# A change to a kernel

A Trainium2 kernel in raw Bass. Each change is traced through the code before it is run; then its result is given, and at the end why.

## The inputs

From the reference program:

~~~python
D_MODEL = 1024
BATCH = 1
SEQ = 512
DEPTH = 1
HEAD_DIM = 64
N_SB = 4
N_MOBA = 4
N_FOX = 4
N_DSA = 4
BRANCH_W = 4 * HEAD_DIM
N_BRANCH = 4
Q_BLOCK = 128
MOBA_BLOCK = 256
MOBA_TOPK = 3
MOBA_Q_CHUNK = 32
DSA_TOPK = 256
IDX_HEADS = 8
IDX_DIM = 32
T5_BUCKETS = 32
T5_MAX_DIST = 128
D_FF = 2816
CONV_W = 3
RMS_EPS = 1e-6
NEG_BIG = -1e30
IN_SIZES = (
    [BRANCH_W] * 3
    + [BRANCH_W] * 3
    + [BRANCH_W] * 3 + [N_FOX]
    + [BRANCH_W, HEAD_DIM, HEAD_DIM]
    + [IDX_HEADS * IDX_DIM, IDX_DIM, IDX_HEADS]
)
P_IN = int(sum(IN_SIZES))
IN_SPLITS = tuple(int(v) for v in np.cumsum(IN_SIZES)[:-1])
DEPTH_2 = 2
MIX_WIDTH = D_MODEL
N_GROUPS = 4
GROUP_WIDTH = MIX_WIDTH // N_GROUPS
EPS = 1e-6
ROPE_THETA = 10000.0
MLA_HEADS = 4
MLA_NOPE = 64
MLA_ROPE = 32
MLA_V = GROUP_WIDTH // MLA_HEADS
MLA_Q_LORA = 256
MLA_KV_LORA = 128
ATTN_BLOCK = 128
SG_HEADS = 4
SG_CHUNK = 128
SG_HALF = GROUP_WIDTH
HG_HEADS = 4
HG_KEY = 128
HG_VAL = GROUP_WIDTH // HG_HEADS
RET_QK = 64
def setup_inputs(seed=0):
    out = dict(first_inputs(seed))
    for name, value in second_inputs(seed + 1).items():
        if name != "x":
            out[name + "_2"] = value
    return out
def setup_inputs(seed=0):
    import zlib
    import numpy as np
    out = dict(_drawn_inputs(seed))
    spreads = {}
    factors = {}
    for name, (base, spread) in spreads.items():
        noise = np.random.default_rng([zlib.crc32(name.encode()), seed]).standard_normal(out[name].shape)
        drawn = base * np.exp(spread * noise) if base else spread * noise
        out[name] = __import__('jax').numpy.asarray(drawn.astype(out[name].dtype))
    for name, factor in factors.items():
        out[name] = (out[name] * factor).astype(out[name].dtype)
    return out
~~~

## The kernel

This version passes the check below. Parts that the changes do not touch are left out, as marked.

~~~python
import itertools
from contextlib import ExitStack
import numpy as np
import concourse.bass as bass
from concourse import mybir
F32 = mybir.dt.float32
F32R = mybir.dt.float32r
BF16 = mybir.dt.bfloat16
U8 = mybir.dt.uint8
I32 = mybir.dt.int32
ACT = mybir.ActivationFunctionType
ALU = mybir.AluOpType
AX = mybir.AxisListType
P = 128
S = 512
TT = S // P
D = 1024
DC = D // P
FF = 2816
FC = FF // P
HD = 64
NH = 4
# ... lines 23 to 25 left out
NEG = -2.0 ** 100
# ... lines 27 to 31 left out
MLA_D = 96
TWO_PI = 2.0 * float(np.pi)
LEVELS = [64, 32, 16, 8, 4]
QUAD, DIAGONAL = len(LEVELS), len(LEVELS) + 1
UNIT_LEVELS = len(LEVELS) + 2
A_COLS = dict(sbq=0, sbk=256, sbv=512, mbq=768, mbk=1024, mbv=1280, fxq=1536, fxk=1792, fxv=2048,
# ... lines 38 to 44 stand in the diff
LATENT = 100
A_ROWS = dict(mix=0, ffn=8, fin1=16, fin2=24, conv_b=32)
A_NROWS = 32 + 2 * FC
L_ROWS = dict(ffn1=0, mix=8, q=16, kv=18, sg=19, lb=21, hg=25, ret=27, ffn2=29, ple=37)
# ... lines 49 to 68 left out
def t5_bucket(n):
    n = np.maximum(n, 0)
    large = 16 + (np.log(np.maximum(n, 1) / 16.0) / np.log(8.0) * 16).astype(np.int64)
    return np.where(n < 16, n, np.minimum(large, 31))
def constants():
# ... lines 74 to 90 left out
    cols[:, 1] = np.where(p % 64 < 32, -1.0, 1.0)
    cols[:, 2] = inv32[p % 16]
    cols[:, 3] = np.where(p % 32 < 16, -1.0, 1.0)
    c["cols"] = cols
    headsel = np.zeros((P, 2, P))
    for h in range(NH):
        headsel[h, h // 2, (h % 2) * 64:(h % 2) * 64 + 64] = 1.0
    c["headsel"] = headsel.reshape(P, -1)
    return {k: np.asarray(v, np.float32) for k, v in c.items()}
# ... lines 100 to 111 stand in the diff
    lev = [(p[None, :] // m % 2 == 1) & (p[:, None] // m == p[None, :] // m - 1) for m in LEVELS]
    lev.append((p[:, None] // 4 == p[None, :] // 4) & (p[:, None] < p[None, :]))
    lev.append(p[:, None] == p[None, :])
    return np.concatenate(lev, 1).astype(np.float32)
RET = dict(within=(0, NH * P), query=(NH * P, 2 * P), key=((NH + 2) * P, NH), chunk=((NH + 2) * P + NH, 2),
# ... lines 117 to 124 left out
    key = [np.exp((P - 1 - p).astype(f32) * g) for g in lg]
# ... lines 126 to 145 left out
    def up(self, *what):
        self.n += self.unit
        if what:
            self.same(*what)
        return self.sem, self.unit
    def same(self, *what):
        assert what not in self.book.marks, what
        self.book.marks[what] = (self.name, self.n)
class Engine(Count):
    def at(self, *what):
        known = self.book.known
        if known is None:
            return self.sem, 1
        name, n = known.marks[what]
        return self.book.sems[name], n
    def last(self):
        return self.sem, self.n
def program(nc, x, out, k, scratch, book):
# ... lines 164 to 168 left out
    levels = sb("levels", [P, UNIT_LEVELS * P], U8)
# ... lines 170 to 178 left out
    rcol = sb("rcol", [P, TT])
# ... lines 180 to 182 left out
    xh, xl = sb("xh", [P, DC, S], F32R), sb("xl", [P, DC, S], F32R)
# ... lines 184 to 188 left out
    sb("between", [P, 40])
# ... lines 190 to 193 left out
    nrm = sb("nrm", [P, 3, S])
# ... lines 195 to 198 left out
    def area(n, at=None):
        if at is not None:
            spot[0] = at
        a = spot[0]
        spot[0] += n
        assert spot[0] <= ARENA, spot[0]
        return arena[:, a:a + n]
    def chunks(a, n=2):
        return a.rearrange("p (c t) -> p c t", c=n)
    gained = [(ar[:, 4096 + c * S:4608 + c * S], ar[:, a:a + S])
              for c, a in enumerate([0, S] + [22784 + j * S for j in range(DC - 2)])]
    squared = [area(S, a) for a in [1024 + j * S for j in range(6)] + [18208, 18720]]
    renormed = [area(S, a) for a in (19232, 20544, 21056)]
    xraw = area(4096, 8192).rearrange("p (i d) -> p i d", i=TT)
    rows_a = area(P)
    rows_c = area(3 * P).rearrange("p (j q) -> p j q", j=3)
# ... lines 215 to 221 stand in the diff
    zlog = area(1024)
    mbq, mbk, fxq, fxk, dsq = (chunks(area(1024)) for _ in range(5))
    mbv, fxv = (area(1024).rearrange("p (i d) -> p i d", i=TT) for _ in range(2))
# ... lines 225 to 228 left out
    ixk = area(512)
    dsv = area(TT * 72).rearrange("p (i d) -> p i d", i=TT)
# ... lines 231 to 234 left out
    sel = chunks(area(1536), 3)
    top8 = area(8)
# ... lines 237 to 244 stand in the diff
    yh, yl = operand(0), operand(4096)
    mh, ml = operand(9216), operand(13312)
    def hidden_at(n, far):
        if n < 4:
            return op_hi[:, n, :], op_lo[:, n, :]
        if far and n < 12:
            return xh[:, n - 4, :], xl[:, n - 4, :]
# ... lines 252 to 316 left out
    bank = [ctx.enter_context(nc.psum_tensor(f"bank{i}", [P, S], F32)) for i in range(8)]
    SC, PT, OB = bank[4:6], bank[6], bank[7]
# ... lines 319 to 323 left out
    split = book.sems["pieces_split"]
    T = Engine(book, book.sems["tensor_done"], "tensor_done")
    V = Engine(book, book.sems["vector_done"], "vector_done")
    A = Engine(book, book.sems["scalar_done"], "scalar_done")
    Q = Engine(book, book.sems["stores"], "stores")
    used = Count(book, book.sems["pieces_used"], "pieces_used")
    used_at = Count(book, None, "piece_of_products")
# ... lines 331 to 335 left out
    spills = Count(book, book.sems["spills"], "spills", 16)
    Q.unit = 16
    pair_of = {}
    done_at = {}
    block = ctx.enter_context(nc.Block())
    ident = C("ident")
    @block.sync
    def _(sp):
        def load(dst, src, *what):
            sp.dma_start(dst, src).then_inc(*loads.up(*what))
        def rowload(dst, src, n):
            load(dst[0:n, :], src.rearrange("(c q) -> c q", q=P))
        def piece(*parts):
            s = load_at.n % 2
            for dst, src in parts:
                if load_at.n >= 2:
                    sp.wait_ge(split, 2 * load_at.n - 2)
                sp.dma_start(dst(raw[:, s, :]), src).then_inc(landed[s], 16)
# ... lines 354 to 378 left out
        def row(dst, src, n, *what):
            sp.dma_start(dst[0:n, :], src.rearrange("(c q) -> c q", q=P)).then_inc(*row_loads.up(*what))
# ... lines 381 to 383 left out
        sp.dma_start(rows_a[0:8, :], k["norm_mix_g"][0].rearrange("(c q) -> c q", q=P)).then_inc(*first_loads.up("first"))
# ... lines 385 to 395 left out
        sp.dma_start(t5_in[0:32, :], k["t5_bias"]).then_inc(*row_loads.up())
        sp.dma_start(onehot[0:32, :], k["onehot"][0:32, :]).then_inc(*row_loads.up())
        whole(w, A_COLS["sbk"])
# ... lines 399 to 402 left out
                                ("ple_norm_2", 37, 8)):
                row(rows_l[l * L_NROWS + at:], k[name][l], n)
# ... lines 405 to 412 stand in the diff
        whole(w, A_COLS["dsk"])
        piece(some(w, A_COLS["ixk"], 40, 0), some(w, A_COLS["fxf"], NH, HD))
        for name in ("fxq", "fxk", "fxv"):
# ... lines 416 to 425 left out
        def ffn(w_gate, w_up, w_down, between=None):
# ... lines 427 to 441 left out
        up = k["w_up"][0]
# ... lines 443 to 498 left out
    def _(pool):
        for n in range(book.known.pieces if book.known else 4):
# ... lines 501 to 504 left out
            pool.tensor_scalar(wh[:, s, :], raw[:, s, :], 1.0, 0.0, ALU.mult, ALU.add).then_inc(split, 1)
            pool.wait_ge(split, 2 * n + 1)
# ... lines 507 to 509 left out
            ins.then_inc(split, 1)
    @block.tensor
    def _(pe):
        slabs = {}
        turn = [0]
        def slab_start(key, wide=False, ring=2):
            s = (turn[0] + 1) % (3 if wide else ring)
            turn[0] = s
            if s in slabs:
                pe.wait_ge(*T.at("evac", *slabs[s]))
            slabs[s] = key
            pair_of[key] = s
            return s
        def piece_split(part):
            pe.wait_ge(split, 2 * used_at.n + part)
# ... lines 525 to 527 left out
        def products(psum, cols, rhs, wait=True):
            last = len(rhs) - 1
            if wait:
                piece_split(1)
            for i, (xhi, xlo) in enumerate(rhs):
                pe.matmul(psum, cols(wh, i), xhi, start=(i == 0), stop=False)
                pe.matmul(psum, cols(wh, i), xlo, start=False, stop=False)
            if wait:
                piece_split(2)
            for i, (xhi, xlo) in enumerate(rhs):
                ins = pe.matmul(psum, cols(wl, i), xhi, start=False, stop=(i == last))
            return ins
# ... lines 540 to 542 left out
        def gemm_fm(key, rhs, ready=None, order=range(DC), wide=False, late=DC):
# ... lines 544 to 551 left out
            for at, b in steps if late < DC else ((0, 0), (0, 1)):
                if at == 0:
                    pe.wait_ge(split, 2 * used_at.n + 2 * (b if late < DC else 0) + 2)
                for i in order[at:at + late]:
                    xhi, xlo = rhs[i]
                    if b == 0:
                        pe.wait_ge(*T.at("xl", ready, i))
# ... lines 559 to 566 left out
        def gemm_half(key, rhs, b, wide=False):
# ... lines 568 to 570 left out
        def token_major(s, rhs, cols, both_parts=None, middle=None):
            last = len(rhs) - 1
            for tiles in ((0, 2), (1, 3)):
# ... lines 574 to 583 left out
                    for j, (xhi, _) in enumerate(rhs):
                        ins = pe.matmul(out[i], xhi[:, i * P:i * P + P], cols(wl, j), start=False, stop=(j == last))
# ... lines 586 to 598 stand in the diff
            pe.wait_ge(split, 2 * used_at.n + 3)
            ins = token_major(s, rhs, lambda w, j: w[:, :, j * P:j * P + P], (split, 2 * used_at.n + 4), middle)
            used.up()
            used.up("gemm", *key)
            ins.then_inc(used.sem, 2)
            used_at.up()
            used_at.up()
# ... lines 606 to 608 left out
        def grains_fm(key, rhs, ring=2):
# ... lines 610 to 626 left out
        def grains_tm(key, rhs, ring=2):
# ... lines 628 to 631 left out
            pe.wait_ge(split, 2 * used_at.n + 3)
            for tiles in ((0, 2), (1, 3)):
# ... lines 634 to 639 left out
                if tiles[0] == 0:
                    pe.wait_ge(split, 2 * used_at.n + 4)
# ... lines 642 to 653 left out
        xk, yk, mk = parts(xh, xl, DC), parts(yh, yl, DC), parts(mh, ml, DC)
# ... lines 655 to 663 left out
        def norm(tag, src, one):
            for i in range(len(src)):
                norm_part(tag, src, one, i)
        def pair_values(u, value, turned):
            hh, i = head_block(u)
            for j in range(i + 1):
                for a in range(2):
# ... lines 671 to 684 stand in the diff
                hh, i = head_block(u)
                pe.wait_ge(*T.at("prob", tag, u))
                if u >= 1:
                    pe.wait_ge(*T.at("probT", tag, u - 1))
                p = (prob if mode == 1 else lprob)[:, u % 2, :]
                for j in range(i + 1):
                    ins = pe.transpose(PT[:, j * P:j * P + P], p[:, j * P:j * P + P], ident)
                ins.then_inc(*T.up("turned", tag, u))
                if u + 2 < NH * TT:
                    scores(u + 2)
                if between:
                    between(u)
                if u % 2:
                    pe.wait_ge(*T.at("probT", tag, u))
                    pair_values(u, value, probT if mode == 1 else lprobT).then_inc(*T.up("pv", tag, u))
                if behind:
                    behind(u)
        def attentions(runs, between, begun):
            n = NH * TT
            def scores(v):
                tag, score, _ = runs[v // n]
                u = v % n
                if v >= 2:
                    pe.wait_ge(*T.at("score_used", runs[(v - 2) // n][0], (v - 2) % n))
                score(SC[v % 2], *head_block(u)).then_inc(*T.up("score", tag, u))
# ... lines 710 to 712 left out
            for v in range(len(runs) * n):
                tag, _, value = runs[v // n]
# ... lines 715 to 726 left out
                if u % 2:
                    pe.wait_ge(*T.at("probT", tag, u))
                    pair_values(u, value, probT).then_inc(*T.up("pv", tag, u))
        pe.wait_ge(*T.at("first"))
        pe.transpose(bank[0][:, 0:DC], rows_a[0:DC, :], ident[0:DC, 0:DC]).then_inc(*T.up("gain_turned"))
# ... lines 732 to 739 left out
        def first_slab(key):
            s = slab_start(key)
            o = [bank[2 * s][:, :], bank[2 * s + 1][:, :]]
            def first(b, i):
# ... lines 744 to 748 left out
            pe.wait_ge(split, 1)
            for i in range(3):
                pe.wait_ge(*T.at("xl", "gained", i))
                first(0, i)
            pe.wait_ge(split, 2)
            for i in range(3):
                second(0, i)
            for i in range(3, 6):
                pe.wait_ge(*T.at("xl", "gained", i))
                first(0, i)
                second(0, i)
                if i == 3:
                    pe.wait_ge(split, 3)
# ... lines 762 to 764 left out
            for i in (6, 7):
                pe.wait_ge(*T.at("xl", "gained", i))
# ... lines 767 to 769 left out
            pe.wait_ge(split, 4)
# ... lines 771 to 776 left out
        def second_slab(key):
# ... lines 778 to 780 left out
            for i, (xhi, xlo) in enumerate(gained):
                pe.matmul(bank[2 * s][:, :], cols(wh, i), xhi, start=(i == 0), stop=False)
                pe.matmul(bank[2 * s][:, :], cols(wh, i), xlo, start=False, stop=False)
                if i == 4:
                    pe.wait_ge(*T.at("acc", "mix"))
                    pe.matmul(SC[0][:, :], ones[:, 0, :], squared[0], start=True, stop=True)\
                        .then_inc(*T.up("ms", "mix"))
            piece_split(2)
            for i, (xhi, xlo) in enumerate(gained):
# ... lines 790 to 792 left out
            pe.transpose(PT[:, 0:A_NROWS], rows_a[0:A_NROWS, :], ident[0:A_NROWS, 0:A_NROWS])
            for j in range(3):
# ... lines 795 to 832 stand in the diff
            a = 1 if mask == "strict" else 0
            return pe.matmul(o[:, i * P:i * P + P], ident16[:, :], mask16[:, a:a + P], start=False, stop=True)
# ... lines 835 to 837 left out
        def score_sb(o, hh, i):
            qk(o, heads(sbq, hh), heads(sbk, hh), i)
            return diagonal(o, i, "strict")
        def score_mb(o, hh, i):
            return qk(o, heads(mbq, hh), heads(mbk, hh), i, False)
        def score_fx(o, hh, i):
            qk(o, heads(fxq, hh), heads(fxk, hh), i)
            return diagonal(o, i, "causal")
        def score_ds(o, hh, i):
# ... lines 847 to 859 stand in the diff
            elif what == "table":
                decay_table(b)
# ... lines 862 to 870 left out
        def branch(key, rhs2, wide=False):
# ... lines 872 to 875 left out
        def branches(key, j, rhs2):
# ... lines 877 to 887 left out
            for c, psum in enumerate(banks):
# ... lines 889 to 891 left out
                if c == 1:
                    ins.then_inc(*T.up("gemm", *key, j))
            piece_used(ins, "gemm", *key, j + 1)
        def decay_table(hh):
# ... lines 896 to 898 left out
            pe.matmul(bank[2 * s][:, :], one[:, 1, hh, :], cum[0:NH, :], start=True, stop=True)\
                .then_inc(*T.up("gemm", "fxt", hh))
# ... lines 901 to 903 left out
        pe.wait_ge(*T.at("evac", "dst"))
        pe.wait_ge(*T.at("evac", "ix"))
# ... lines 906 to 930 left out
        def ffn(tag, rhs, after, far, between=lambda q, kk: None):
# ... lines 932 to 938 left out
            for q in range(4):
                s = slab_start((tag, "d", q), True)
                for kk in range(FC // 2):
# ... lines 942 to 948 left out
                    def first(b):
# ... lines 950 to 984 left out
        for l in range(LAYERS):
# ... lines 986 to 999 left out
            def rotations(key, first, n, ready):
                s = slab_start(key)
                pe.wait_ge(*T.at("evac", *ready))
                for i in range(n):
                    src = kpe if first == NH else qh[first + i][64:96, :]
# ... lines 1005 to 1032 left out
            def latent_values():
                s = slab_start(("uv", l))
                ins = token_major(s, kv_in, piece_cols(256, 512, 256))
                piece_used(ins, "gemm", "uv", l)
                done_at["uv", l] = now[0]
                yield "end"
# ... lines 1039 to 1154 left out
            def ret_swaps(n0):
                for n in (n0, n0 + 1):
                    src = (rk, rq)[n // 2][:, n % 2, :]
# ... lines 1158 to 1214 left out
            def between(u):
# ... lines 1216 to 1292 left out
    def _(act):
        def copy_pair(key, dst, scale=1.0, f=ACT.Copy):
            s = evac_start(key)
            for b in range(2):
                ins = act.activation(dst[b], bank[2 * s + b][:, :], f, scale=scale)
                ins.then_inc(*A.up(*(("evac", *key) if b == 1 else ())))
        def evac_start(key):
            act.wait_ge(*A.at("gemm", *key))
            return pair_of[key]
        def copy_tm(key, dst, f=ACT.Copy):
            copy_pair(key, [dst[:, 2 * b:2 * b + 2, :].rearrange("p i d -> p (i d)") for b in range(2)], f=f)
        def first_parts(tag, src, dst, ready="xn", begin=0, scale=1.0):
            for i, a in enumerate(src):
# ... lines 1306 to 1309 left out
                act.activation(dst[:, i, :], a, ACT.Copy, scale=scale).then_inc(*A.up("xh", tag, i))
        def normed_input(tag, after, c, gain, dst, first_gain=None):
            act.wait_ge(*A.at("added", after, c))
            act.activation(dst[:, c, :], h[:, c, :], ACT.Copy, scale=gain[:, c:c + 1]).then_inc(*A.up("xh", tag, c))
# ... lines 1314 to 1329 left out
        def root(psum, *what, log=nrm[:, 0, :], y=nrm[:, 1, :]):
            ln_exp()
            act.wait_ge(*A.at(*what))
            act.activation(log, psum, ACT.Ln, bias=eps[:, 0:1]).then_inc(*A.up())
            act.wait_ge(*A.last())
            act.activation(y, log, ACT.Exp, scale=-0.5).then_inc(*A.up("rt", *what[1:]))
# ... lines 1336 to 1338 left out
        def attention(tag, between, begun=None):
            def expo(u):
                n = (head_block(u)[1] + 1) * P
                act.wait_ge(*A.at("negmax", tag, u))
                if u >= 2:
                    act.wait_ge(*A.at("turned", tag, u - 2))
                act.activation(lprob[:, u % 2, 0:n], SC[u % 2][:, 0:n], ACT.Exp, bias=stat[:, u % 2, 1:2],
                               accum_out=stat[:, u % 2, 2:3]).then_inc(*A.up("score_used", tag, u))
            expo(0)
            if begun:
                begun()
            for u in range(NH * TT):
                if u + 1 < NH * TT:
                    expo(u + 1)
                n = (head_block(u)[1] + 1) * P
                act.wait_ge(*A.at("turned", tag, u))
                act.activation(lprobT[:, u % 2, 0:n], PT[:, 0:n], ACT.Copy).then_inc(*A.up("probT", tag, u))
                if between:
                    between(u)
                if u % (2 * TT) == 2 * TT - 1:
                    c = u // (2 * TT)
                    act.wait_ge(*A.at("pv", tag, u))
                    act.activation(cq[:, c, :], OB[:, :], ACT.Copy).then_inc(*A.up("o", tag, c))
# ... lines 1362 to 1382 left out
        def out_half(tag, u, b):
            c = u // (2 * TT)
            act.wait_ge(*A.at("pv", tag, u))
            if b and c == 0:
                act.wait_ge(*A.at("branch_split", b - 1))
                if b >= 2:
                    act.wait_ge(*A.at("evac", "branch", b - 2, DC // 2 - 1))
            act.activation(attn[:, c, :], OB[:, :], ACT.Copy).then_inc(*A.up("o", tag, c))
            act.wait_ge(*A.last())
            act.activation(op_hi[:, b % 2 * 2 + c, :], attn[:, c, :], ACT.Copy).then_inc(*A.up("branch_first", b, c))
        def gate_on(b, g, dst):
            s = evac_start(("gate", b, g))
            if b < 3 and 4 * b + g >= 2:
                act.wait_ge(*A.at("evac", "branch", *divmod(4 * b + g - 2, DC // 2)))
            for c in range(2):
                act.activation(dst[:, c, :], bank[2 * s + c][:, :], other_table(ACT.Tanh), scale=0.5)\
                    .then_inc(*A.up(*(("evac", "gate", b, g) if c else ())))
        def decay_table(hh):
# ... lines 1401 to 1421 stand in the diff
                a = soft[:, u % 2, 0:n]
                act.wait_ge(*A.at("score", "sb", u))
                if u >= 2:
                    act.wait_ge(*A.at("score_used", "sb", u - 2))
                act.activation(a, SC[u % 2][:, 0:n], ACT.Abs).then_inc(*A.up())
                act.wait_ge(*A.last())
                act.activation(a, a, ACT.Exp, scale=-1.0).then_inc(*A.up())
                act.wait_ge(*A.last())
                act.activation(a, a, ACT.Ln, bias=1.0).then_inc(*A.up("soft", u))
            ln_exp()
            soft3(0)
            for u in range(NH * TT):
                n = (head_block(u)[1] + 1) * P
                if u + 1 < NH * TT:
                    soft3(u + 1)
                act.wait_ge(*A.at("score_used", "sb", u))
# ... lines 1438 to 1448 stand in the diff
        act.wait_ge(*A.at("gain_turned"))
        act.activation(pcol[:, 0:DC], bank[0][:, 0:DC], ACT.Copy).then_inc(*A.up("gain"))
        act.wait_ge(*A.at("gain"))
        for c in range(DC):
            act.wait_ge(*A.at("x_turned", c))
            act.activation(gained[c][0], bank[4 + c % 4][:, :], ACT.Copy, scale=pcol[:, c:c + 1])\
                .then_inc(*A.up("xh", "gained", c))
            odd = c if c == DC - 1 else c - 1
            if odd > 0 and odd % 2:
                act.wait_ge(*A.at("xl", "gained", odd))
                act.activation(h[:, odd, :], bank[4 + odd % 4][:, :], ACT.Copy).then_inc(*A.up("h_in", odd))
        for c in range(DC):
            act.wait_ge(*A.at("h_in", c))
            act.activation(squared[c], h[:, c, :], ACT.Square).then_inc(*A.up("sq", "mix", c))
        root(SC[0][:, :], "ms", "mix")
        act.wait_ge(*A.at("cols_turned"))
        n = LAYERS * L_NROWS
        act.activation(pcol[:, DC:A_NROWS], PT[:, DC:A_NROWS], ACT.Copy).then_inc(*A.up())
# ... lines 1467 to 1493 stand in the diff
            if m == 0:
                act.wait_ge(*A.at("ix_score", n // 4))
            if n >= 2:
                act.wait_ge(*A.at("ix_added", n - 2))
            act.activation(soft[:, n % 2, 0:w], (SC[0], SC[1], PT, OB)[m][:, 0:w], ACT.Relu)\
                .then_inc(*A.up("ix_used", n))
        act.wait_ge(*A.at("zlog"))
        a = cum[0:NH, :]
        act.activation(a, zlog[0:NH, 0:S], ACT.Abs).then_inc(*A.up())
        act.wait_ge(*A.last())
        act.activation(a, a, ACT.Exp, scale=-1.0).then_inc(*A.up())
        act.wait_ge(*A.last())
        act.activation(a, a, ACT.Ln, bias=1.0).then_inc(*A.up("zsoft"))
# ... lines 1507 to 1517 left out
        def ffn(tag, after, far, between=lambda n: None):
# ... lines 1519 to 1528 left out
        def conv_ffn():
            root(PT[:, :], "ms", "ffn", 0)
            for n in range(FC):
                for a in range(2):
                    ch, at = n + a * FC, n % 2 * 2 + a
                    act.wait_ge(*A.at("padded", n, a))
                    act.activation(conv[:, at, :], padded[:, at, 0:S], ACT.Identity, scale=convw[:, 0, ch:ch + 1],
                                   bias=pcol[:, A_ROWS["conv_b"] + ch:A_ROWS["conv_b"] + ch + 1])\
# ... lines 1537 to 1554 left out
        for l in range(LAYERS):
# ... lines 1556 to 1559 left out
            def sigmoids(j):
                act.wait_ge(*A.at("evac", "hf", j, l))
                for i in (2 * j, 2 * j + 1):
                    act.activation(hS[:, i, :], hS[:, i, :], other_table(ACT.Sigmoid)).then_inc(*A.up("sigmoid", i, l))
            def keys(j):
                act.wait_ge(*A.last())
                for i in (2 * j, 2 * j + 1):
                    act.activation(hk[:, i, :], hS[:, i, :], ACT.Identity, scale=lbs[:, l, 2, i:i + 1],
                                   bias=lbs[:, l, 1, i:i + 1]).then_inc(*A.up("hk", i, l))
# ... lines 1569 to 1579 left out
            def rows_in(name, dst, f=ACT.Copy):
                s = evac_start((name, l))
                for i in range(TT):
                    act.activation(dst[:, i, :], bank[2 * s + i // 2][:, i % 2 * 256:i % 2 * 256 + 256], f,
                                   scale=rcol[:, i:i + 1]).then_inc(*A.up(*(("evac", name, l) if i == TT - 1 else ())))
            def level_copy(n):
# ... lines 1586 to 1588 left out
                src = SC[n % 2][:, :].rearrange("p (i t) -> p i t", i=TT)
# ... lines 1590 to 1596 left out
            def latent_in(n):
                for j in range(2):
                    if done_at["uq", j, l] == n:
                        s = evac_start(("uq", j, l))
                        act.wait_ge(*A.at("lvl", 3 * UNIT_LEVELS - 1, l))
                        for b in range(2):
                            ins = act.activation(qh[2 * j + b][0:MLA_D, :], bank[2 * s + b][0:MLA_D, :], ACT.Copy,
                                                 scale=MLA_D ** -0.5)
# ... lines 1605 to 1698 left out
            def begun():
# ... lines 1700 to 1707 left out
            def lout_first(i):
                src = (cq, zu, hgate, rgate)[i // 2][:, i % 2, :]
                act.activation(lout_operand(i)[0], src, ACT.Copy).then_inc(*A.up("xh", f"lout{l}", i))
            def between(u):
# ... lines 1712 to 1779 left out
            def gate_half(j, c):
# ... lines 1781 to 1793 left out
                act.activation(scaled[:, c % 4, :], h[:, c, :], ACT.Copy,
                               scale=pcol[:, A_ROWS["fin2"] + c:A_ROWS["fin2"] + c + 1]).then_inc(*A.up("scaled", c))
# ... lines 1796 to 1806 left out
        act.activation(a, bank[2 * pair_of["gate", f"p{LAYERS - 1}", 3]][:, 0:TT], ACT.Ln, bias=eps[:, 0:1]).then_inc(*A.up())
        act.wait_ge(*A.last())
        act.activation(nrm[:, 1, 0:TT], a, ACT.Exp, scale=-0.5).then_inc(*A.up("rt", "fin"))
# ... lines 1810 to 1816 left out
    def _(v):
        def evac_start(key):
            v.wait_ge(*V.at("gemm", *key))
            return pair_of[key]
# ... lines 1821 to 1846 left out
        def rstd_last(tag, dst=None, y=nrm[:, 1, :], t=nrm[:, 2, :]):
# ... lines 1848 to 1854 left out
        def rstd(x, tag, dst=None):
# ... lines 1856 to 1861 left out
        def attention(tag, between, begun=None):
            def peak(u):
                n = (head_block(u)[1] + 1) * P
                v.wait_ge(*V.at("score", tag, u))
                last()
                v.tensor_reduce(stat[:, u % 2, 0:1], SC[u % 2][:, 0:n], AX.X, ALU.max).then_inc(*V.up())
                last()
                ts(stat[:, u % 2, 1:2], stat[:, u % 2, 0:1], -1.0, None, ALU.mult, None, "negmax", tag, u)
            def shares(u):
                n = (head_block(u)[1] + 1) * P
                v.wait_ge(*V.at("score_used", tag, u))
                v.reciprocal(stat[:, u % 2, 3:4], stat[:, u % 2, 2:3]).then_inc(*V.up())
                last()
                ts(lprob[:, u % 2, 0:n], lprob[:, u % 2, 0:n], stat[:, u % 2, 3:4], None, ALU.mult, None,
                   "prob", tag, u)
            for u in range(NH * TT):
                if u == 0:
                    peak(0)
                    if begun:
                        begun()
                    shares(0)
                if u + 1 < NH * TT:
                    peak(u + 1)
                    shares(u + 1)
                between(u)
        def attentions(runs, between):
            m = NH * TT
            def peak(w):
                tag, table = runs[w // m]
                u = w % m
                hh, i = head_block(u)
                n = (i + 1) * P
# ... lines 1894 to 1899 stand in the diff
                    v.wait_ge(*V.at("evac", "fxt", hh))
                if tag == "ds" and i:
# ... lines 1902 to 1930 left out
        def gate_branch(b, g, gate, tmp):
            s = evac_start(("branch", b, g))
            v.wait_ge(*V.at("evac", "gate", b, g))
            for c in range(2):
                m = mixed[:, 2 * g + c, :]
                done = ("evac", "branch", b, g) if c else ()
                if b == 0:
                    stt(m, gate[:, c, :], 1.0, bank[2 * s + c][:, :], ALU.add, ALU.mult, *done)
                else:
                    last()
# ... lines 1941 to 1947 stand in the diff
        v.memset(ones[:, 2, :], 1.0 / 128).then_inc(*V.up())
        v.wait_ge(*V.at("gain"))
        for c in range(DC):
            v.wait_ge(*V.at("xh", "gained", c))
            stt(gained[c][1], bank[4 + c % 4][:, :], pcol[:, c:c + 1], gained[c][0].bitcast(F32), ALU.mult,
                ALU.subtract, "xl", "gained", c)
            if c % 2 == 0:
                v.tensor_copy(h[:, c, :], bank[4 + c % 4][:, :]).then_inc(*V.up("h_in", c))
        for c in range(1, DC):
            v.wait_ge(*V.at("sq", "mix", c))
# ... lines 1958 to 1966 left out
        for c in range(DC + 1):
            if c == 2:
                first_out(("sbk",), sbk, 1.0)
            if c < DC:
                if c >= 3:
                    v.wait_ge(*V.at("xl", "mix", c - 3))
                stt(renormed[c % 3], hk8[c], pcol[:, c:c + 1], r, ALU.mult, ALU.mult, "xn", "mix", c)
# ... lines 1974 to 1980 stand in the diff
        v.wait_ge(*V.at("cols_in"))
        a0, a1 = (lcol[:, l * L_NROWS + 21:l * L_NROWS + 25] for l in range(LAYERS))
        e0, e1, m, r = (nrm[:, 2, 4 * i:4 * i + 4] for i in range(4))
# ... lines 1984 to 2013 left out
        for u in range(NH * TT):
            n = (head_block(u)[1] + 1) * P
            sp, pr, z = soft[:, u % 2, 0:n], prob[:, u % 2, 0:n], SC[u % 2][:, 0:n]
# ... lines 2017 to 2021 left out
                v.wait_ge(*V.at("turned", "sb", u - 2))
# ... lines 2023 to 2029 stand in the diff
        v.wait_ge(*V.at("evac", "dst"))
        z = zlog[0:NH, 0:S]
        ts(z, z, foxb[0:NH, :], None, ALU.add, None, "zlog")
# ... lines 2033 to 2049 left out
        def largest_behind(u):
            for n in ROUNDS[u]:
# ... lines 2052 to 2057 left out
                if round_no == TOPK // 8 - 1:
                    last()
                    ts(acc, acc, -2e38, NEG, ALU.is_gt, ALU.mult, "sel", i - 1)
        def decay_sums():
            z = zlog[0:NH, 0:S]
            v.wait_ge(*V.at("zsoft"))
            last()
            stt(z, z, 0.0, cum[0:NH, :], ALU.min, ALU.subtract)
# ... lines 2066 to 2072 stand in the diff
            if w == 0:
                decay_sums()
# ... lines 2075 to 2119 left out
        def down(tag, scale, then, gain, hi, lo, stats=1, between=lambda q: None):
# ... lines 2121 to 2134 left out
        def gated(tag, after, far, between=lambda n: None):
# ... lines 2136 to 2157 left out
        def conv_up():
            v.memset(padded[:, :, 0:2], 0.0).then_inc(*V.up())
            rstd(PT[:, :], ("ffn", 0))
            for n in range(FC):
# ... lines 2162 to 2166 left out
                for a in range(2):
                    src, dst = padded[:, j + a, :], conv[:, j + a, :]
# ... lines 2169 to 2223 left out
        for l in range(LAYERS):
# ... lines 2225 to 2259 left out
            def split(a, m):
# ... lines 2261 to 2417 left out
            def between(u):
# ... lines 2419 to 2509 left out
            def lout_rest(i):
                src = (cq, zu, hgate, rgate)[i // 2][:, i % 2, :]
# ... lines 2512 to 2573 left out
def build(nc, arrays, known=None):
# ... lines 2575 to 2577 left out
    scratch = nc.dram_tensor("t5_by_distance", (8, 640), F32).ap()
# ... lines 2579 to 2594 left out
~~~

## The check

Each version is built for the chip and then run in the instruction-level simulator with its race detector on. The run must end, and the outputs must be finite and agree with the reference within bounds. A version can fail by a data race, a semaphore race, a deadlock, NaN or inf, wrong values, a read of memory that it has not written, or a refusal by the build. The simulator fills memory that was never written with NaN and refuses most reads of bytes that still belong to an earlier tile.

## Change 1, to the kernel above

~~~diff
--- before.py
+++ after.py
@@ -38,7 +38,7 @@
               fxf=2304, dsq=2308, dsk=2564, dsv=2628, ixq=2692, ixk=2948, ixw=2980)
 B_COLS = dict(cq=0, ckv=256, zu=416, zv=672, hq=928, hf=1440, hi=1952, hg=2208,
               rq=2464, rk=2720, rv=2976, rg=3232)
-SB_BEHIND = ("mbq", "mbk", "mbv", "dsq", "ix", "dst", "fxq", "fxk")
+SB_BEHIND = ("mbq", "mbk", "mbv", "dsq", "ix", "dsf", "fxq", "fxk")
 ROUNDS = [(2 * u, 2 * u + 1) for u in range(16)] + [(32 + u,) for u in range(16)]
 LOUT_ORDER = (6, 0, 4, 5, 7, 1, 2, 3)
 UNITS = NH * UNIT_LEVELS
@@ -100,12 +100,12 @@
 def first_constants():
     p = np.arange(P)
     onehot = np.zeros((P, 640))
-    onehot[t5_bucket(511 - np.arange(640)), np.arange(640)] = 1.0
+    onehot[t5_bucket(np.arange(640) - P), np.arange(640)] = 1.0
     pick = np.zeros((P, 2, NH, P))
     for h in range(NH):
         pick[h, 0, h, :] = 1.0
         pick[h, 1, h, :] = -1.0
-    c = dict(onehot=onehot, flip=np.eye(P)[::-1], pick=pick.reshape(P, -1))
+    c = dict(onehot=onehot, pick=pick.reshape(P, -1))
     return {k: np.asarray(v, np.float32) for k, v in c.items()}
 def level_masks():
     p = np.arange(P)
@@ -215,7 +215,6 @@
     rows_l = area(P)
     t5_in = area(8)
     t5_rev = area(640)
-    t5_rows = area(4096, 14200).rearrange("p (h u) -> p h u", h=8)
     attn = chunks(area(1024, 0))
     sbq, sbk = chunks(area(1024)), chunks(area(1024))
     sbv = area(1024).rearrange("p (i d) -> p i d", i=TT)
@@ -237,8 +236,9 @@
     gates_at = spot[0]
     gates = chunks(area(2048), 4)
     bias = area(4096).rearrange("p (h u) -> p h u", h=8)
+    latents = area(S, gates_at)
     levels_in = area(UNIT_LEVELS * P, gates_at + 2048)
-    onehot, flip = area(640, gates_at), area(P)
+    onehot = area(640, gates_at)
     pick = area(1024, gates_at + 2048 + 4096)
     def operand(at, n=DC):
         return chunks(ar[:, at:at + n * S], n)
@@ -405,8 +405,7 @@
         sp.dma_start(foxb[0:4, :], k["fox_b_f"].rearrange("a h -> h a")).then_inc(*row_loads.up("rows"))
         whole(w, A_COLS["sbk"] + P)
         load(const[:, P:], k["const"][:, P:])
-        for name, dst in (("flip", flip), ("pick", pick)):
-            load(dst, k[name])
+        load(pick, k["pick"])
         load(levels_in, k["levels"], "params")
         for name in ("sbv", "mbq", "mbk", "mbv", "dsq", "ixq"):
             slab(w, A_COLS[name])
@@ -586,13 +585,6 @@
                 if middle and tiles[0] == 0:
                     middle()
             return ins
-        def both_slots_fm(key, rhs):
-            assert used_at.n % 2 == 0
-            s = slab_start(key)
-            for p in range(2):
-                pe.wait_ge(split, 2 * used_at.n + 2 * p + 2)
-                ins = products(bank[2 * s + p][:, :], lambda w, i: w[:, p, i * P:i * P + P], rhs, wait=False)
-            ins.then_inc(*T.up("gemm", *key))
         def gemm_tm(key, rhs, middle=None):
             assert used_at.n % 2 == 0
             s = slab_start(key)
@@ -671,14 +663,19 @@
                     ins = pe.matmul(OB[a * HD:a * HD + HD, i * P:i * P + P], value(hh - 1 + a, j),
                                     turned[:, a, j * P:j * P + P], start=(j == 0), stop=(j == i))
             return ins
-        def attention(tag, score, value, mode, between=None, begun=None, behind=None):
+        def attention(tag, score, value, mode, between=None, begun=None, behind=None, around=None):
             def scores(u):
                 hh, i = head_block(u)
                 if u >= 2:
                     pe.wait_ge(*T.at("score_used", tag, u - 2))
                 score(SC[u % 2], hh, i).then_inc(*T.up("score", tag, u))
-            scores(0)
-            scores(1)
+            def first_scores():
+                scores(0)
+                scores(1)
+            if around:
+                around(first_scores)
+            else:
+                first_scores()
             if begun:
                 begun()
             for u in range(NH * TT):
@@ -795,38 +792,37 @@
                 pe.transpose(PT[:, 128 + 44 * j:172 + 44 * j], rows_c[0:44, j, :], ident[0:44, 0:44])
             n = LAYERS * L_NROWS
             pe.transpose(PT[:, 264:264 + n], rows_l[0:n, :], ident[0:n, 0:n]).then_inc(*T.up("cols_turned"))
-            pe.matmul(OB[0:8, :], t5_in[0:32, :], onehot[0:32, 0:512], start=True, stop=True)\
+            pe.matmul(OB[0:8, :], t5_in[0:32, :], onehot[0:32, P:P + S], start=True, stop=True)\
                 .then_inc(*T.up("t5a"))
             gemm_half(key, gained, 1)
         def rank_one_first():
             pe.wait_ge(*T.at("rstd", "mix"))
+            pe.wait_ge(*T.at("t5_kept"))
             for i in range(TT):
-                ins = pe.matmul(SC[1][:, i:i + 1], nrm[:, 1, i * P:i * P + P], ident[:, 0:1], start=True, stop=True)
+                ins = pe.matmul(OB[:, i:i + 1], nrm[:, 1, i * P:i * P + P], ident[:, 0:1], start=True, stop=True)
             ins.then_inc(*T.up("rcol_mix"))
         first_slab(("sbq",))
         second_slab(("sbk",))
-        gemm_tm(("sbv",), gained, rank_one_first)
         tiles = {}
+        def latent_values():
+            s = slab_start(("dst",))
+            pe.wait_ge(*T.at("evac", "dsf"))
+            for i in range(TT):
+                ins = pe.transpose(bank[2 * s][:, i * P:i * P + P], latents[:, i * P:i * P + P], ident)
+            ins.then_inc(*T.up("gemm", "dst"))
         def behind(names, key, u):
             name = names[u // 2]
+            if u == 14:
+                latent_values()
+            if u == 1:
+                pe.wait_ge(*T.at("evac", "sbv"))
             if name == "mbv":
                 if u % 2 == 0:
                     tiles[name] = grains_tm((name, *key), xk)
                 for _ in range(3):
                     next(tiles[name])
-            elif name == "dst":
-                if u % 2 == 0:
-                    both_slots_fm(("dsf",), xk)
-                else:
-                    gemm_tm((name, *key), xk)
             else:
                 gemm_half((name, *key), xk, u % 2)
-        pe.wait_ge(*T.at("t5_rows"))
-        pe.wait_ge(*T.at("rcol_mix_in"))
-        for i in range(8):
-            if i >= 2:
-                pe.wait_ge(*T.at("bias", i - 2))
-            pe.matmul(SC[i % 2][:, :], flip, t5_rows[:, i, :], start=True, stop=True).then_inc(*T.up("flip", i))
         def heads(a, hh):
             return a[hh % 2 * HD:hh % 2 * HD + HD, hh // 2, :]
         def diagonal(o, i, mask):
@@ -847,13 +843,16 @@
             r = slice(hh % 2 * HD, hh % 2 * HD + HD)
             return pe.matmul(o[:, 0:(i + 1) * P], dsq[r, hh // 2, i * P:i * P + P], dsk[r, 0:(i + 1) * P],
                              start=True, stop=True)
-        pe.wait_ge(*T.at("bias", 7))
-        pe.wait_ge(*T.at("evac", "sbv"))
-        pe.wait_ge(*T.at("t5_kept"))
-        pe.wait_ge(*T.at("masks"))
-        pe.wait_ge(*T.at("xl", "mix", DC - 1))
+        def values_around(first_scores):
+            def middle():
+                rank_one_first()
+                pe.wait_ge(*T.at("evac", "sbk"))
+                pe.wait_ge(*T.at("t5_kept"))
+                pe.wait_ge(*T.at("masks"))
+                first_scores()
+            gemm_tm(("sbv",), gained, middle)
         attention("sb", score_sb, lambda hh, j: sbv[:, j, hh * HD:hh * HD + HD], 1,
-                  lambda u: behind(SB_BEHIND, (), u))
+                  lambda u: behind(SB_BEHIND, (), u), around=values_around)
         def gate_or_branch(what, b, g=0, n=0):
             if what == "gate":
                 gemm_half(("gate", b, g), xk, n)
@@ -1401,21 +1400,23 @@
             s = evac_start(("fxt", hh))
             act.wait_ge(*A.at("score_used", "mb", 2 * TT * (hh // 2) + 2 * TT - 2 + hh % 2))
             act.activation(bias[:, hh, :], bank[2 * s][:, :], ACT.Copy).then_inc(*A.up("evac", "fxt", hh))
+        def latent_rows_in():
+            s = evac_start(("dsf",))
+            act.activation(latents[HD:P, :], bank[2 * s][HD:P, :], ACT.Copy).then_inc(*A.up())
+            act.activation(latents[0:HD, :], bank[2 * s + 1][0:HD, :], ACT.Copy).then_inc(*A.up())
+            act.activation(zlog[0:NH, 0:S], bank[2 * s + 1][HD:HD + NH, :], ACT.Copy).then_inc(*A.up())
         def latent_keys_in():
-            s = evac_start(("dsf",))
+            s = pair_of[("dsf",)]
             for a in range(2):
                 act.activation(dsk[a * HD:a * HD + HD, :], bank[2 * s][0:HD, :], ACT.Copy).then_inc(*A.up())
             for a in range(4):
-                act.activation(ixk[32 * a:32 * a + 32, :], bank[2 * s + 1][0:32, :], ACT.Copy).then_inc(*A.up())
-            act.activation(zlog[0:NH, 0:S], bank[2 * s + 1][HD:HD + NH, :], ACT.Copy).then_inc(*A.up("evac", "dsf"))
+                ins = act.activation(ixk[32 * a:32 * a + 32, :], bank[2 * s + 1][0:32, :], ACT.Copy)
+                ins.then_inc(*A.up(*(("evac", "dsf") if a == 3 else ())))
         def latent_values_in():
             s = evac_start(("dst",))
-            for b in range(2):
-                src = bank[2 * s + b][:, :].rearrange("p (i d) -> p i d", i=2)
-                dst = dsv[:, 2 * b:2 * b + 2, :]
-                act.activation(dst[:, :, 0:HD], src[:, :, HD:P], ACT.Copy).then_inc(*A.up())
-                act.activation(dst[:, :, HD:], src[:, :, P + 32:P + 40], ACT.Copy)\
-                    .then_inc(*A.up(*(("evac", "dst") if b else ())))
+            src = bank[2 * s][:, :].rearrange("p (i d) -> p i d", i=TT)
+            act.activation(dsv[:, :, 0:HD], src[:, :, HD:P], ACT.Copy).then_inc(*A.up())
+            act.activation(dsv[:, :, HD:], src[:, :, 32:40], ACT.Copy).then_inc(*A.up("evac", "dst"))
         def stick_breaking():
             def soft3(u):
                 n = (head_block(u)[1] + 1) * P
@@ -1438,11 +1439,15 @@
                 act.activation(prob[:, u % 2, 0:n], prob[:, u % 2, 0:n], ACT.Exp).then_inc(*A.up("prob", "sb", u))
                 act.wait_ge(*A.at("turned", "sb", u))
                 act.activation(probT[:, u % 2, 0:n], PT[:, 0:n], ACT.Copy).then_inc(*A.up("probT", "sb", u))
+                if u == 0:
+                    first_values()
                 if u == 2 * TT:
                     out_half("sb", u - 1, 0)
-                if u == 11:
+                if u == 12:
+                    latent_rows_in()
+                if u == 13:
                     latent_keys_in()
-                if u == 12:
+                if u == 15:
                     latent_values_in()
             out_half("sb", NH * TT - 1, 0)
         ln_exp()
@@ -1467,27 +1472,26 @@
         act.activation(convw.rearrange("p j c -> p (j c)"), PT[:, 128:128 + 6 * FC], ACT.Copy).then_inc(*A.up())
         act.activation(lcol[:, :], PT[:, 264:264 + n], ACT.Copy).then_inc(*A.up("cols_in"))
         act.wait_ge(*A.at("t5a"))
-        act.activation(t5_rev[0:8, 0:512], OB[0:8, :], ACT.Copy).then_inc(*A.up("t5_kept"))
+        act.activation(t5_rev[0:8, P:P + S], OB[0:8, :], ACT.Copy).then_inc(*A.up("t5_kept"))
         act.wait_ge(*A.last())
         act.wait_ge(*A.at("t5_masked"))
         act.dma_start(scratch, t5_rev[0:8, :]).then_inc(*spills.up("t5_out"))
         first_parts("mix", [renormed[c % 3] for c in range(2)], xh)
-        act.wait_ge(*A.at("t5_out"))
-        toeplitz = bass.AP(tensor=scratch.tensor, offset=0, ap=[[1, P], [640, 8], [1, 512]])
-        act.dma_start(t5_rows, toeplitz).then_inc(*spills.up("t5_rows"))
         first_parts("mix", [renormed[c % 3] for c in range(DC)], xh, begin=2)
-        act.wait_ge(*A.at("rcol_mix"))
-        act.activation(rcol[:, :], SC[1][:, 0:TT], ACT.Copy).then_inc(*A.up("rcol_mix_in"))
-        s = evac_start(("sbv",))
-        act.wait_ge(*A.at("rcol_mix_in"))
-        for i in range(TT):
-            act.activation(sbv[:, i, :], bank[2 * s + i // 2][:, i % 2 * 256:i % 2 * 256 + 256], ACT.Copy,
-                           scale=rcol[:, i:i + 1]).then_inc(*A.up(*(("evac", "sbv") if i == TT - 1 else ())))
         act.wait_ge(*A.at("lb_in"))
         act.activation(nrm[:, 2, 0:8], nrm[:, 2, 0:8], ACT.Exp).then_inc(*A.up("lb_exp"))
-        for i in range(8):
-            act.wait_ge(*A.at("flip", i))
-            act.activation(bias[:, i, :], SC[i % 2][:, :], ACT.Copy).then_inc(*A.up("bias", i))
+        def first_values():
+            act.wait_ge(*A.at("rcol_mix"))
+            act.activation(rcol[:, :], OB[:, 0:TT], ACT.Copy).then_inc(*A.up("rcol_mix_in"))
+            s = evac_start(("sbv",))
+            act.wait_ge(*A.at("rcol_mix_in"))
+            for i in range(TT):
+                act.activation(sbv[:, i, :], bank[2 * s + i // 2][:, i % 2 * 256:i % 2 * 256 + 256], ACT.Copy,
+                               scale=rcol[:, i:i + 1]).then_inc(*A.up(*(("evac", "sbv") if i == TT - 1 else ())))
+            act.wait_ge(*A.at("levels"))
+            act.wait_ge(*A.at("t5_out"))
+            toeplitz = bass.AP(tensor=scratch.tensor, offset=1, ap=[[1, P], [640, 8], [1, 512]])
+            act.dma_start(bias, toeplitz).then_inc(*spills.up("bias"))
         stick_breaking()
         for n in range(24):
             m, w = n % 4, (n // 8 + 2) * P
@@ -1894,6 +1898,8 @@
                 a, z = prob[:, u % 2, 0:n], SC[u % 2][:, 0:n]
                 v.wait_ge(*V.at("score", tag, u))
                 last()
+                if w == 0:
+                    v.wait_ge(*V.at("bias"))
                 if w >= 2:
                     v.wait_ge(*V.at("turned", runs[(w - 2) // m][0], (w - 2) % m))
                 if tag == "fx" and i == 0:
@@ -1941,7 +1947,7 @@
                     stt(tmp[:, c, :], gate[:, c, :], 1.0, bank[2 * s + c][:, :], ALU.add, ALU.mult, *done)
                     last()
                     tt(m, m, tmp[:, c, :], ALU.add, *(("mixed", 2 * g + c) if b == 3 else ()))
-        v.memset(t5_rev[0:8, 512:640], NEG).then_inc(*V.up("t5_masked"))
+        v.memset(t5_rev[0:8, 0:P], NEG).then_inc(*V.up("t5_masked"))
         v.memset(eps[:, :], EPS).then_inc(*V.up("eps"))
         v.memset(ones[:, 0, :], 1.0 / D).then_inc(*V.up())
         v.memset(ones[:, 1, :], 1.0 / 256).then_inc(*V.up())
@@ -1974,7 +1980,7 @@
             if c:
                 rest("mix", c - 1, renormed[(c - 1) % 3], xh[:, c - 1, :], xl[:, c - 1, :])
         v.wait_ge(*V.at("params"))
-        v.tensor_copy(levels[:, :], levels_in).then_inc(*V.up())
+        v.tensor_copy(levels[:, :], levels_in).then_inc(*V.up("levels"))
         v.tensor_copy(ident16[:, :], ident).then_inc(*V.up())
         v.memset(mask16[:, P:P + 2], NEG).then_inc(*V.up())
         v.tensor_copy(mask16[:, 0:P], C("causal")).then_inc(*V.up("masks"))
@@ -2023,7 +2029,7 @@
             v.tensor_tensor_scan(pr[:, ::-1], sp[:, ::-1], sp[:, ::-1], 0.0, ALU.add, ALU.bypass).then_inc(*V.up())
             last()
             tt(pr, z, pr, ALU.subtract, "score_used", "sb", u)
-            if u and u % 2 == 0 and SB_BEHIND[u // 2 - 1] != "dst":
+            if u and u % 2 == 0 and SB_BEHIND[u // 2 - 1] != "dsf":
                 w_in_out(SB_BEHIND[u // 2 - 1])
         w_in_out(SB_BEHIND[-1])
         branch_rest(0)
@@ -2066,7 +2072,7 @@
             last()
             v.tensor_tensor_scan(cum[0:NH, :], z, z, 0.0, ALU.add, ALU.bypass).then_inc(*V.up("cum"))
         def by_distance(first):
-            return lambda hh, n: bias[:, first + hh, S - n:S]
+            return lambda hh, n: bias[:, first + hh, 0:n][:, ::-1]
         def later(w):
             if w < len(ROUNDS):
                 largest_behind(w)
~~~

### Trace

1. Hunks in order.
   - `SB_BEHIND` has "dsf" in place of "dst".
   - `onehot` holds bucket(m-128), and `flip` goes.
   - `t5_rows` goes, `latents` (512 columns at `gates_at`) comes, and the flip load goes.
   - `both_slots_fm` goes; `attention` on PE gains `around`.
   - t5a uses columns 128:640, and the rank-one product moves from SC[1] to OB.
   - The sbv product wraps the first scores.
   - "dst" becomes four PE transposes of `latents`, and the flip matmuls go.
   - ACT gains `latent_rows_in`, `first_values` and a direct Toeplitz DMA into `bias`.
   - VectorE waits "bias", masks columns 0:128, marks "levels", skips "dsf" and reads bias reversed.

2. Does the reversed table give the same distances? After the change `t5_rev[h,m]` is t5(m-128) for m in 128..639 and NEG below. The DMA has offset 1, so `bias[p,h,u]` = rev[1+p+u]. With `bias[:, first + hh, 0:n][:, ::-1]`, key k reads u = n-1-k, hence rev[p+n-k], distance n-128+p-k, the query minus the key. At n=128, p=0, k=1 the index is 127, which is NEG. At n=512, p=127, k=0 it is 639, the last column. The old form gave 384+p-(512-n+k), the same number. The DRAM maximum is 7*640+1+127+511 = 5119, inside 8*640. A reversed VectorE operand is already built by `sp[:, ::-1]`.

3. Who writes the scratch before it is read? VectorE's `t5_masked` and ACT's own `t5_kept` precede the `t5_out` DMA, and columns 0:128 plus 128:640 cover the row. ACT waits `t5_out` at 16 before issuing "bias" (32), so no intermediate count is shared. VectorE waits "bias" at w == 0, before any use of the table. The Trainium skill's DMA page says only the full increment proves that data landed; both waits are for the full count.

4. What else lies under `bias`? `levels_in` starts at its first column, 896 wide. ACT waits "levels", the VectorE copy out of it. `pick` starts at `gates_at + 2048 + 4096`, just past bias. The low parts of `gained` (22784..25856) may lie there too, though the base of `gates` is not printed. The last reader of `gained` is the sbv product, and `evac_start(("sbv",))` waits it before the DMA. Either way it is ordered.

5. `latents` covers `onehot`, whose reader is t5a. ACT waited "t5a" long before u == 12. Later `gates` writes come from ACT's `gate_on`, after `latent_values_in` waited the transposes. Allocation: `levels_in`, `onehot` and `pick` each give an explicit position, so the moved cursor shifts nothing among them.

6. OB reuse. t5a writes OB[0:8], ACT copies it out, and `rank_one_first` waits "t5_kept" before writing columns 0:4. ACT reads them in `first_values`, after probT 0. The next PE write to OB is `pair_values(1)`, which waits probT 1, later on ACT than the read of OB. `behind` at u == 1 also waits "evac","sbv" before that product reads sbv.

7. Removed PE waits. `xl mix 7`: the VectorE loop ends its `rest` calls before "masks", and PE waits "masks" before the scores, so the same counter covers xl, and through it xh. "bias" 7 guarded SC and the flips, now gone. SC[0] held the mean square; VectorE's rstd depends on ACT's root reading it, and "masks" follows. Bank 5's early x tiles are read by VectorE before "masks" and by ACT before "t5_kept". PT's column transposes are copied by ACT before prob 0.

8. Does the wrapped start deadlock? PE, inside sbv's middle, waits rstd, t5_kept, evac sbk and masks. VectorE needs "params", a load issued ahead of the sbv slab, and xh parts, which ACT makes before `stick_breaking`. ACT then waits score 0, which `first_scores` supplies. PE finishes sbv and waits prob 0. ACT at u=0 waits turned 0, then rcol_mix and gemm sbv, both already issued. PE u=0 runs mbq on slab 0 (sbk evacuated); u=1 waits sbv, evacuated by ACT without needing score 2 first, because `first_values` precedes iteration 1. No cycle in printed lines. VectorE lines 1984 to 2013 are left out.

9. Slabs: sbq 1, sbk 0, sbv 1, mbq 0, mbk 1, mbv 0, dsq 1, ix 0, dsf 1 (u=10), fxq 0 (u=12), dst 1 (u=14), fxk 0 (u=14). fxq waits evac ix, done by VectorE at u=10. dst waits evac dsf: ACT does it at u=13, which needs only turned 13. fxk waits evac fxq: VectorE does it at u=14 after score 14, issued by PE at u=12, and ACT's soft 14 runs in its iteration 13. ACT u=12 waits gemm dsf from PE u=11. ACT u=15 waits gemm dst from PE u=14. After the loop the next slab is 1, evacuated at ACT u=15.

10. Pieces: the load order is mbq, mbk, mbv, dsq, ixq, dsk, ixk+fxf, fxq. Two `gemm_half` calls consume dsk and ixk+fxf, where before one shared pair was read twice. The `whole` layout already feeds `gemm_half(key, gained, 1)` for sbk. Its body is left out, as is `w_in_out`.

11. Is the transposed layout right? Bank 2s rows 64:128 hold dsv (2628 = 2564+64). Bank 2s+1 rows 0:32 hold ixk, 32:40 ixw, 64:68 fxf. `latents[HD:P]` and `latents[0:HD]` fill all 128 rows. Tile i transposed has dsv in columns 64:128 and ixw in 32:40, which are exactly the slices read; dsv has 72 columns, 64+8. Rows 40:64 come from weight columns not reloaded. Do they bring NaN? The piece slot was filled whole by earlier pieces, so they are stale but finite. Starts at 0 and 64 are legal and all PSUM traffic is fp32.

12. `zlog` and the ixk copies: "evac","dsf" marks the last ixk copy, after `latents` and zlog, so the PE transposes and the bank 2 overwrite come after all reads. VectorE waits "evac","dst" before touching zlog. The index row of t5_rev may underlie ixk, but ACT waited t5_out at u=0.

13. Weighing: no fault followed from any step. The riskiest access is the Toeplitz DMA landing in `bias` during the first attention; `evac_start(("sbv",))`, `act.wait_ge(*A.at("levels"))` and VectorE's "bias" wait close it. Next is OB shared by the rank-one product, closed by probT 1. Residual doubt sits in omitted lines. The forecast is a pass.

Verdict before the run: it passes the check (chance of passing: 82 in 100).

### Result

The version passed the check. It also gave the right result on a Trainium2 chip.

## Why change 1 passed

A near version failed with a data race:

~~~text
PsumBankConflict: PSUM bank conflict (core 0): PE WRITE(bank7) and the earlier Activation READ(bank7) both use PSUM bank 7, partitions 0-31, and nothing orders them: the earlier instruction is Activation instruction #27 and engine PE is only synchronized with Activation instructions through #23.
Prior Instruction I-21974 : ACT Activation wait:S[tensor_done]>=12 out=[dt.float32@arena_set+13064:[[26920, 8], [1, 512]]] in=[dt.float32@bank7_set:[[512, 8], [1, 512]], 0, 1, 0] func=ActivationFunctionType.Copy  update:S[scalar_done]++1
[cut]
~~~

From that version to this one:

~~~diff
--- before.py
+++ after.py
@@ -798,4 +798,5 @@
         def rank_one_first():
             pe.wait_ge(*T.at("rstd", "mix"))
+            pe.wait_ge(*T.at("t5_kept"))
             for i in range(TT):
                 ins = pe.matmul(OB[:, i:i + 1], nrm[:, 1, i * P:i * P + P], ident[:, 0:1], start=True, stop=True)
~~~

`rank_one_first` now writes `OB[:, i:i + 1]`; before the change it wrote `SC[1]`. OB is bank7, which the t5a product has just filled and which ScalarE empties with `act.activation(t5_rev[0:8, P:P + S], OB[0:8, :], ACT.Copy)`. The line that keeps the two apart is `pe.wait_ge(*T.at("t5_kept"))`, placed before the matmul loop.

The near version lacks only that line. Its message names a PE write of bank7 against ScalarE instruction #27. That instruction has an 8-partition input from bank7, a 512-column output in the arena and a wait on tensor_done >= 12, so it is the t5 copy. PE was synchronized only through #23. The remaining wait, `T.at("rstd", "mix")`, does not cover the copy, which ScalarE issues after the root and the column copies. The `t5_kept` wait in `middle` comes after `rank_one_first()` has run, too late.

The deciding rule is in the message: both accesses use one bank and the same partitions, and nothing orders them. The Trainium skill's PSUM page agrees: TensorE writing while ScalarE reads one bank and quadrant raises an error and can give wrong data. The near version's behaviour on a chip is not run.

On the later side, `rcol` is read from OB in `first_values`, before the probT 1 copy that PE awaits before `pair_values` writes OB.

The trace in hindsight. The forecast was right. Step 6 decided it: it gives both sides of the OB reuse, "t5_kept" before the rank-one write and probT 1 before the next product. Step 13 is incomplete where it says "Next is OB shared by the rank-one product, closed by probT 1": probT 1 closes only the later side, and the near version failed on the earlier side, which `t5_kept` closes. It also ranks the Toeplitz DMA above this bank. The recounts hold: 7*640+1+127+511 = 5119, the last t5_rev column is 639, and dst falls in slab 1, bank 2. Steps 8, 10 and 11 leaned on omitted lines: VectorE's preparation, `gemm_half`, `w_in_out` and the piece layout. The pass settles those doubts for the checker, and the chip run gave the right result.

To carry over. When a change moves a product into a PSUM bank that another engine is still emptying, find the wait that covers that copy before the first new write, and separately the wait that protects the new result from the next write; a wait placed after the product does not help.
